# A change to a kernel

A Trainium2 kernel in raw Bass. Each change is traced through the code before it is run; then its result is given, and at the end why.

## The inputs

From the reference program:

~~~python
D_MODEL = 1024
BATCH = 1
SEQ = 512
DEPTH = 2
HEAD_DIM = 64
N_NSA_HEADS = 4
N_SSD_HEADS = 8
N_FOX_HEADS = 4
D_NSA = N_NSA_HEADS * HEAD_DIM
D_SSD = N_SSD_HEADS * HEAD_DIM
D_FOX = N_FOX_HEADS * HEAD_DIM
D_MIX = D_NSA + D_SSD + D_FOX
NSA_N_KV_TENSORS = 6
NSA_CMP_BLOCK = 32
NSA_CMP_STRIDE = 16
NSA_SLC_BLOCK = 64
NSA_TOP_N = 16
NSA_WINDOW = 512
NSA_Q_BLOCK = 64
SSD_GROUPS = 2
SSD_D_STATE = 64
SSD_CONV = 4
SSD_CHUNK = 128
SSD_CONV_DIM = D_SSD + 2 * SSD_GROUPS * SSD_D_STATE
FOX_Q_BLOCK = 128
D_FF = 2816
N_EXPERTS = 8
TOP_K = 2
MOE_BLOCK = 128
N_DENSE = (DEPTH + 1) // 2
N_MOE = DEPTH // 2
RMS_EPS = 1e-6
IN_SIZES = (D_NSA, NSA_N_KV_TENSORS * HEAD_DIM, 3 * N_NSA_HEADS,
            D_SSD, SSD_CONV_DIM, N_SSD_HEADS,
            D_FOX, D_FOX, D_FOX, N_FOX_HEADS)
D_IN = sum(IN_SIZES)
kernel_name = 'hybrid_nsa_ssd_fox_moe_block'
~~~

The reference program's inputs, by name, type and shape:

~~~text
x: float32 [1, 512, 1024]
attn_norm: float32 [2, 1024]
w_in: float32 [2, 1024, 2712]
nsa_q_norm: float32 [2, 64]
nsa_k_norm: float32 [2, 64]
nsa_cmp_pe_k: float32 [2, 32, 64]
nsa_cmp_pe_v: float32 [2, 32, 64]
nsa_cmp_w_k: float32 [2, 2048, 64]
nsa_cmp_w_v: float32 [2, 2048, 64]
ssd_conv_w: float32 [2, 4, 768]
ssd_conv_b: float32 [2, 768]
ssd_dt_bias: float32 [2, 8]
ssd_a_log: float32 [2, 8]
ssd_d: float32 [2, 8]
ssd_norm: float32 [2, 512]
fox_q_norm: float32 [2, 64]
fox_k_norm: float32 [2, 64]
fox_f_bias: float32 [2, 4]
w_out: float32 [2, 1024, 1024]
ffn_norm: float32 [2, 1024]
ffn_w1: float32 [1, 1024, 2816]
ffn_w3: float32 [1, 1024, 2816]
ffn_w2: float32 [1, 2816, 1024]
moe_router: float32 [1, 1024, 8]
moe_w1: float32 [1, 8, 1024, 2816]
moe_w3: float32 [1, 8, 1024, 2816]
moe_w2: float32 [1, 8, 2816, 1024]
~~~

## The kernel

This version passes the check below. Parts that the changes do not touch are left out, as marked.

~~~python
import concourse.bass as bass
from concourse import mybir
from concourse.alu_op_type import AluOpType as ALU
F32 = mybir.dt.float32
F32R = mybir.dt.float32r
BF16 = mybir.dt.bfloat16
I32 = mybir.dt.int32
ACT = mybir.ActivationFunctionType
AX = mybir.AxisListType
P = 128
DEPTH = 2
SEQ = 512
DM = 1024
NT = SEQ // P
KT = DM // P
HD = 64
NQ = 4
NF = 4
NS = 8
D_IN = 2712
D_FF = 2816
NE = 8
CMP_BLK, CMP_STRIDE = 32, 16
NC = (SEQ - CMP_BLK) // CMP_STRIDE + 1
EPS = 1e-6
TINY = 1.1754943508222875e-38
NEG = -1e30
BIG_ID = 1 << 20
C_Q, C_KV, C_G, C_Z, C_XBC, C_DT = 0, 256, 640, 652, 1164, 1932
N_XBC = 768
N_TOK = D_IN - N_XBC
O_DT = C_XBC
O_QF = O_DT + NS
O_KF = O_QF + 256
O_VF = O_KF + 256
O_FF = O_VF + 256
W_IN = [(C_XBC, 384, True, 0), (C_XBC + 384, 384, True, 3),
        (C_DT, 390, False, O_DT), (C_DT + 390, 390, False, O_DT + 390),
        (0, 388, False, 0), (388, 388, False, 388), (776, 388, False, 776)]
NW_IN = len(W_IN)
WO_N = 256
NW_OUT = DM // WO_N
WBUF = 392
XM = N_XBC // P
TURNS = [(t, half) for t in range(NT) for half in range(2)]
FFC = 256
NCH = D_FF // FFC
FK = FFC // P
NB = 2
HALVES = SEQ // (NB * P)
NSEG = NE * HALVES
DENSE_ITEMS = HALVES
MOE_ITEMS = 12
assert MOE_ITEMS >= 2 * SEQ // (NB * P) + NE - 1
PAIR = 2 * NCH
START = 4
SLOTS = NE * SEQ
R_CW, R_CB, R_QN, R_KN, R_QF, R_KF, R_PE = 0, 24, 30, 31, 32, 33, 34
NR = R_PE + CMP_BLK
N_PARAMS = 14
NCR = 2 * NF + 2
def build_program(nc, x, attn_norm, w_in, nsa_q_norm, nsa_k_norm, pe_k, pe_v, w_ck, w_cv,
# ... lines 63 to 66 left out
    def place(name, shape, dtype=F32, at=None):
        size = mybir.dt.size(dtype)
        for n in shape[1:]:
            size *= n
        size += -size % 32
        start = top[0] if at is None else at
        if at is None:
            top[0] += size
        else:
            region_end[0] = max(region_end[0], start + size)
        return nc.alloc_sbuf_tensor_at("b_" + name, shape, dtype, offset=start), start + size
    region_end = [0]
    def fixed(name, shape, dtype=F32):
        return place(name, shape, dtype)[0]
# ... lines 81 to 99 left out
    g_row = fixed("g_row", [P, DM])
# ... lines 101 to 155 left out
    XH, o = place("XH", [P, NT, DM], at=base)
# ... lines 157 to 238 left out
    bank = [nc.alloc_psum_tensor(f"bank{n}", [P, 512], F32) for n in range(8)]
    h_rows = nc.dram_tensor("h_rows", (SEQ, DM), F32).ap()
    slot_rows = nc.dram_tensor("slot_rows", (SLOTS + NB * P, 2), I32).ap()
    mix_sems = []
    def sem(name):
        mix_sems.append(nc.alloc_semaphore(name))
        return mix_sems[-1]
    x_loaded = [sem(f"x_loaded{i}") for i in range(NT)]
    x_again = [sem(f"x_again{i}") for i in range(NT)]
    wraw_loaded = [sem(f"wraw_loaded{i}") for i in range(2)]
    (grow_loaded, params_loaded, wcmp_loaded, router_loaded, stored) = map(
        sem, ("grow_loaded", "params_loaded", "wcmp_loaded", "router_loaded", "stored"))
# ... lines 251 to 275 left out
    f_hi, f_lo, f_used2 = sem("f_hi"), sem("f_lo"), sem("f_used2")
# ... lines 277 to 282 left out
    slots_taken = sem("slots_taken")
    x_stacked, part_out, part_sum, y_step = sem("x_stacked"), sem("part_out"), sem("part_sum"), sem("y_step")
    def keep(name):
        return nc.alloc_semaphore(name)
    clearing, pool_past = keep("clearing"), keep("pool_past")
    setup_done, setup_dve, layer_done, layer_go = keep("setup_done"), keep("setup_dve"), keep("layer_done"), keep("layer_go")
    pool_done, w0_loaded = keep("pool_done"), keep("w0_loaded")
    scattered, slots_loaded, x_gathered, y_added = (keep("scattered"), keep("slots_loaded"), keep("x_gathered"),
                                                    keep("y_added"))
    units = []
    for j, (_, w, channels, off) in enumerate(W_IN):
        for m in range(w // P if channels else NT):
            units.append((j, m, channels, off, w))
# ... lines 296 to 299 left out
    NU = len(att)
# ... lines 301 to 303 left out
    def x_bank(i, kk):
        return 6 + kk % 2 if isinstance(i, int) else 7
# ... lines 306 to 309 left out
    def x_rows(t, src):
        return src[t * P:(t + 1) * P, :]
    def bc(ap, *shape):
        return ap.to_broadcast([P, *shape])
# ... lines 314 to 324 left out
    dense2 = ffn_w2.rearrange("l (k p) n -> p (l k) n", p=P)
    moe2 = moe_w2.rearrange("l e (k p) n -> p (l e k) n", p=P)
    block_cm = nc.Block()
    block = block_cm.__enter__()
    @block.sync
    def _(sp):
        def load_x(layer, dst, sems):
            with sp.If(layer < 1):
                for t in range(NT):
                    sp.dma_start(dst[:, t, :], x_rows(t, x)).then_inc(sems[t], 16)
                sp.nop()
            with sp.Else():
                for t in range(NT):
                    sp.dma_start(dst[:, t, :], x_rows(t, out)).then_inc(sems[t], 16)
                sp.nop()
        def load_ffn(w13, w2, n, c, s, krow, frow, parts=(0, 1, 2)):
            for part in parts:
                if n is not None:
                    sp.wait_ge(f_lo, n * 3 + (part - 5 + START))
                if part == 2:
                    sp.dma_start(f_w2[:, s], w2[:, bass.ds(frow + c * FK, FK), :]).then_inc(f_loaded[s][2], 16)
                else:
                    ks, rows = slice(part * KT // 2, (part + 1) * KT // 2), krow(part)
                    for i in range(2):
                        sp.dma_start(f_w13[:, s, ks, i, :], w13[i][:, rows, bass.ds(c * FFC, FFC)]).then_inc(
                            f_loaded[s][part], 16)
        def for_layer(layer, expert, body):
            with sp.If(layer < 1):
                body(dense13, dense2, lambda part: slice(part * KT // 2, (part + 1) * KT // 2), 0)
                sp.nop()
            with sp.Else():
                body(moe13, moe2, lambda part: bass.ds(expert * KT + part * KT // 2, KT // 2), expert * (NCH * FK))
                sp.nop()
        def load_w0(layer):
            col, w = W_IN[0][:2]
            sp.dma_start(w_raw[:, 0, :, 0:w], w_in_v[:, layer * KT:(layer + 1) * KT, col:col + w]
                         ).then_inc(w0_loaded, 16)
        with sp.Fori(0, depth) as layer:
            load_x(layer, XH, x_loaded)
            sp.dma_start(g_row[:], attn_norm[bass.ds(layer, 1), :].partition_broadcast(P)).then_inc(grow_loaded, 16)
            for j, (col, w, _, _) in enumerate(W_IN):
                if j >= 2:
                    sp.wait_ge(w_lo_done, j - 1)
                if j == 0:
                    with sp.If(layer < 1):
                        load_w0(0)
                        sp.nop()
# ... lines 372 to 374 left out
                if j == 0:
# ... lines 376 to 391 left out
                    assert len(small) == N_PARAMS
                    sp.wait_ge(setup_done, 1)
                    for dst, src in small:
                        sp.dma_start(dst, src).then_inc(params_loaded, 16)
                    sp.dma_start(slot_v, first_slots[:]).then_inc(router_loaded, 16)
            sp.wait_ge(unit_done, len(units))
            sp.dma_start(wcT[0:HD], w_ck_v[:, bass.ds(layer * CMP_BLK, CMP_BLK), :]).then_inc(wcmp_loaded, 16)
            sp.dma_start(wcT[HD:P], w_cv_v[:, bass.ds(layer * CMP_BLK, CMP_BLK), :]).then_inc(wcmp_loaded, 16)
            sp.wait_ge(h_ready, NT)
            sp.dma_start(g_row[:], ffn_norm[bass.ds(layer, 1), :].partition_broadcast(P)).then_inc(grow_loaded, 16)
            for n in range(NW_OUT):
                j = NW_IN + n
# ... lines 404 to 417 left out
            for t in range(NT):
                sp.wait_ge(h_ready, NT + t + 1)
                sp.dma_start(x_rows(t, h_rows), XH[:, t, :]).then_inc(stored, 16)
            sp.wait_ge(stored, 2 * NT * 16)
            sp.wait_ge(unit_done, len(units) + NW_OUT * NT)
            sp.wait_ge(dest_ready, 1)
            if do_ffn:
              def expert_of(i):
                  return sp.value_load(item[0:1, 1, bass.ds(i, 1)], min_val=0, max_val=NE - 1)
              def first_chunk(w13, w2, krow, frow):
                  load_ffn(w13, w2, None, 0, 0, krow, frow, (0, 1))
                  sp.wait_ge(x_gathered, layer * ((DENSE_ITEMS + 1) * 32) + 32)
                  load_ffn(w13, w2, None, 0, 0, krow, frow, (2,))
# ... lines 431 to 435 left out
              with sp.Fori(0, (layer * (MOE_ITEMS - DENSE_ITEMS) + DENSE_ITEMS) // 2) as pair:
                for odd in range(2):
                  tokens = sp.value_load(item[0:1, 2, bass.ds(pair * 2 + odd, 1)], min_val=0, max_val=SEQ)
                  with sp.If(tokens > 0):
                    def chunks(w13, w2, krow, frow):
                        n = pair * PAIR + odd * NCH
                        load_ffn(w13, w2, n + 1, 1, (odd + 1) % 2, krow, frow)
                        with sp.Fori(1, NCH // 2) as two:
                            load_ffn(w13, w2, n + two * 2, two * 2, odd, krow, frow)
                            load_ffn(w13, w2, n + two * 2 + 1, two * 2 + 1, 1 - odd, krow, frow)
                        load_ffn(w13, w2, n + NCH - 1, NCH - 1, odd, krow, frow)
                    def chunk_0(w13, w2, krow, frow):
                        load_ffn(w13, w2, pair * PAIR + (odd + 1) * NCH, 0, 1 - odd, krow, frow)
                    for_layer(layer, expert_of(pair * 2 + odd), chunks)
                    for_layer(layer, expert_of(pair * 2 + odd + 1), chunk_0)
                    sp.nop()
                  sp.nop()
            sp.wait_ge(layer_done, (layer + 1) * 3)
            sp.sem_inc(clearing, 1)
            if depth == 2:
                with sp.If(layer < 1):
                    load_w0(1)
                    sp.nop()
            sp.wait_ge(pool_done, layer + 1)
            sp.sem_inc(clearing, 1)
            sp.sem_clear(range(mix_sems[0].num, mix_sems[-1].num + 1))
            sp.sem_inc(layer_go, 1)
    @block.gpsimd
    def _(pool):
        def step(ins, count=[0]):
            count[0] += 1
            ins.then_inc(setup_dve, 1)
            pool.wait_ge(setup_dve, count[0])
# ... lines 469 to 479 left out
        for dst, fill in ((cmp_b, NEG), (cmp_01, 0.0)):
# ... lines 481 to 507 left out
        nc.gpsimd.memset(item[:, 1:3, :].bitcast(F32), 0.0)
        step(nc.gpsimd.iota(n_items[:], [[0, 1]], base=DENSE_ITEMS, channel_multiplier=0))
        nc.gpsimd.iota(item[:, 0, 0:DENSE_ITEMS], [[NB, DENSE_ITEMS]], base=0, channel_multiplier=0)
        step(nc.gpsimd.iota(item[:, 2, 0:DENSE_ITEMS], [[0, DENSE_ITEMS]], base=NB * P, channel_multiplier=0))
        nc.gpsimd.nop().then_inc(setup_done, 1)
        pool.dma_start(h_rows[0:P, 0:32], minus_half[:]).then_inc(y_added, 16)
        pool.wait_ge(y_added, 16)
        with pool.Fori(0, depth) as layer:
            n_step = [0]
            def link(ins):
                n_step[0] += 1
                ins.then_inc(pool_step, 1)
                pool.wait_ge(pool_step, n_step[0])
            def power(dst, src, n, wait, count, done, rows=P):
                pool.wait_ge(wait, count)
                nc.gpsimd.tensor_tensor(dst, src, minus_half[0:rows, 0:n], ALU.pow).then_inc(done, 1)
            for t in range(NT):
                power(rs_x[:, t:t + 1], ss_x[:, t:t + 1], 1, ms_ready, t + 1, rs_ready)
            pool.wait_ge(w_hi_done, 1)
            w0 = W_IN[0][1]
            nc.gpsimd.tensor_tensor(w_lo[:, 0, :, 0:w0], w_raw[:, 0, :, 0:w0], w_hi[:, 0, :, 0:w0].bitcast(F32),
                                    ALU.subtract).then_inc(w_lo_done, 1)
            pool.wait_ge(h_ready, NT)
            pool.wait_ge(proj_out, unit_of[3][-1] + 1)
            nc.gpsimd.tensor_tensor(sq_f, proj[:, :, O_QF:O_QF + 512], proj[:, :, O_QF:O_QF + 512],
# ... lines 533 to 552 left out
                def v(t):
                    return t[:].rearrange("p (h d) -> p h d", h=NS)
# ... lines 555 to 589 left out
            def fetch_slots(i):
                n = layer * (DENSE_ITEMS + 1) + i + 1
                blk = pool.value_load(item[0:1, 0, bass.ds(i, 1)], min_val=0, max_val=SLOTS // P)
                pool.dma_start(slots_next[:], slot_v[:, bass.ds(blk, NB), :]).then_inc(slots_loaded, 16)
                pool.wait_ge(slots_loaded, n * 16)
                pool.sem_inc(pool_past, 1)
            def gather():
                for b in range(NB):
                    pool.indirect_dma_start(xblk[:, b, :], None, h_rows,
                                            bass.IndirectOffsetOnAxis(slots_next[:, b, 0:1], 0),
                                            bounds_check=SEQ - 1, oob_is_err=False).then_inc(x_gathered, 16)
            if do_ffn:
# ... lines 602 to 604 left out
              with pool.Fori(0, layer * (MOE_ITEMS - DENSE_ITEMS) + DENSE_ITEMS) as i:
                tokens = pool.value_load(item[0:1, 2, bass.ds(i, 1)], min_val=0, max_val=SEQ)
                with pool.If(tokens > 0):
# ... lines 608 to 612 left out
                    for b in range(2):
                        pool.wait_ge(y_out[b], i + 1 + START)
                    pool.sem_inc(pool_past, 1)
                    for b in range(NB):
                        pool.indirect_dma_start(out, bass.IndirectOffsetOnAxis(slots[:, b, 0:1], 0), y_sb[:, b, :], None,
                                                bounds_check=SEQ - 1, oob_is_err=False, compute_op=ALU.add
                                                ).then_inc(y_added, 16)
                    pool.nop()
                pool.nop()
              items = pool.value_load(n_items[0:1, 0:1], min_val=1, max_val=MOE_ITEMS)
              pool.wait_ge(y_added, (layer * DENSE_ITEMS + items) * 32 + 16)
              pool.wait_ge(x_gathered, (layer * (DENSE_ITEMS + 1) + items + 1) * 32)
              pool.sem_inc(pool_past, 1)
            nc.gpsimd.iota(first_slots[:, 0:NT, 0], [[0, NT]], base=BIG_ID, channel_multiplier=0)
            link(nc.gpsimd.memset(first_slots[:, 0:NT, 1].bitcast(F32), 0.0))
            pool.sem_inc(pool_done, 1)
            pool.wait_ge(layer_go, layer + 1)
            pool.nop()
    @block.tensor
    def _(pe):
        mm, tr = nc.tensor.matmul, nc.tensor.transpose
        def three(dst, ah, al, bh, bl, start, stop):
            mm(dst, ah, bh, start=start, stop=False)
            mm(dst, ah, bl, start=False, stop=False)
            return mm(dst, al, bh, start=False, stop=stop)
        pe.wait_ge(setup_done, 1)
        with pe.Fori(0, depth) as layer:
            n_xt, n_step = [0], [0]
            def finish(ins):
                n_step[0] += 1
                ins.then_inc(pe_step, 1)
                pe.wait_ge(pe_step, n_step[0])
            def transpose_tokens(src, ready, read=xt_lo):
                for t, half in TURNS:
                    n = n_xt[0]
                    if half == 0:
                        pe.wait_ge(h_ready, ready + t + 1)
                    if n >= 4:
                        pe.wait_ge(read, n - 3)
                    for j in range(4):
                        k = 4 * half + j
                        last = tr(bank[xt_bank[n % 4]][:, j * P:(j + 1) * P], src[:, t, k * P:(k + 1) * P], ident[:])
                    last.then_inc(xt_done, 1)
                    n_xt[0] += 1
# ... lines 657 to 686 left out
            def one_transpose(parts, with_lo=False):
                n = n_tr[0]
                if n >= 4:
                    pe.wait_ge(*read_by[n - 4])
                elif n == 2:
                    pe.wait_ge(proj_out, len(units))
                for dst, src, rows in parts(bank[n % 4]):
                    last = tr(dst, src, ident[0:rows, 0:rows])
                last.then_inc(tr_done, 1)
                n_tr[0] += 1
                n_lo[0] += with_lo
                read_by.append((tr_lo, n_lo[0]) if with_lo else (tr_out, n_tr[0]))
# ... lines 699 to 780 left out
            def turn(u):
                pe.wait_ge(exp_done, u + 1)
                for j in range(att[u][1] + 1):
                    last = tr(bank[2 + u % 2][:, tile[j]], prob[:, u % 3, tile[j]], ident[:])
                last.then_inc(pT_done, 1)
            def weigh(u):
                g, i, h, _, vcol, place_ = att[u]
                pe.wait_ge(pT_out_act if by_act[u] else pT_out_dve, nth_out[u])
                if u == first_of[g] and g >= 2:
                    pe.wait_ge(o_read, g - 1)
                for j in range(i + 1):
                    last = mm(bank[6 + g % 2][:, place_:place_ + HD], probT[:, u % 2, tile[j]],
                              proj[:, j, vcol:vcol + HD], start=j == 0, stop=j == i)
                last.then_inc(o_done, 1)
            def cmp_scores(i):
                if i == 0:
                    pe.wait_ge(kcT_lo, 1)
                else:
                    pe.wait_ge(o_read, NT + i)
                for h in range(NQ):
                    o_ = bank[4][:, 256 + 32 * h:256 + 32 * (h + 1)]
                    mm(o_, q_n[:, h, tile[i]], kcT[:, 0, :], start=True, stop=False)
                    mm(o_, q_n[:, h, tile[i]], kcT[:, 1, :], start=False, stop=False)
                    last = mm(o_, ident_b[:], cmp_b[:, i, :], start=False, stop=True)
                last.then_inc(c_scores, 1)
            def cmp_turn(i):
                pe.wait_ge(c_prob, i + 1)
                for h in range(NQ):
                    last = tr(bank[4][0:NC, tile[h]], p_cmp[:, h, 0:NC], ident[:])
                last.then_inc(cT_done, 1)
            def cmp_weigh(i):
                pe.wait_ge(cT_out, i + 1)
                for h in range(NQ):
                    last = mm(bank[4][:, h * HD:(h + 1) * HD], pT_cmp[:, h, :], vc[:], start=True, stop=True)
                last.then_inc(c_out, 1)
# ... lines 816 to 864 left out
            if do_ffn:
# ... lines 866 to 881 left out
              def work(pair, odd, nb, small=False):
                  i = pair * 2 + odd
                  base_n = pair * PAIR + odd * NCH
                  def up(s, b, ks):
                      for k in ks:
                          if b and small:
                              both = xT_hi[:, k, b, :]
                              mm(bank[4 + b][:], both, f_w13_hi[:, s, k, :, :], start=k == 0, stop=False)
                              last = mm(bank[4 + b][:], both, f_w13_lo[:, s, k, :, :], start=False, stop=k == KT - 1)
                              continue
                          last = three(bank[4 + b][:], xT_hi[:, k, b, :], xT_lo[:, k, b, :],
                                       f_w13_hi[:, s, k, :, :], f_w13_lo[:, s, k, :, :], k == 0, k == KT - 1)
                      return last
# ... lines 895 to 907 left out
                  def turn_g(n):
                      for b in range(nb):
                          pe.wait_ge(gu_ready[b], n + 1 + START)
                      for b in range(nb):
                          for k in range(FK):
                              at = (b * FK + k) * P
                              n_ = HD if b and small else P
                              last = tr(bank[6][:, at:at + n_], gate_up[0:n_, b, k * P:(k + 1) * P], ident[0:n_, 0:n_])
                      last.then_inc(gT_done, 1)
                  def chunk(c, s, first_=False, second=False, final=False):
                      n = base_n + c
                      if first_:
                          pe.wait_ge(x_lo, (i + 1) * (KT // 2))
                      pe.wait_ge(f_lo, n * 3 + 1 + START)
                      if not first_:
                          pe.wait_ge(gu_ready[0], n + START)
                      up(s, 0, range(0, KT // 2))
                      if not first_:
                          turn_g(n - 1)
                      pe.wait_ge(f_lo, n * 3 + 2 + START)
                      last = up(s, 0, range(KT // 2, KT))
                      last.then_inc(h13_done[0], 1)
                      if nb == 2:
                          if not first_:
                              pe.wait_ge(gu_ready[1], n + START)
                          elif small:
                              pe.wait_ge(x_stacked, i + 1)
# ... lines 935 to 937 left out
                      if not first_:
                          pe.wait_ge(gT_lo_done, n)
                          if second:
                              for b in range(2):
                                  pe.wait_ge(y_out[b], i + START)
                          pe.wait_ge(f_lo, n * 3 + START)
                          down(1 - s, 0, second, False)
                          down(1 - s, 1, second, False).then_inc(f_used2, 1)
# ... lines 946 to 955 left out
                  pe.wait_ge(gT_lo_done, n + 1)
                  pe.wait_ge(f_lo, n * 3 + 3 + START)
                  down(odd, 0, False, True)
                  turn_x(i + 1, 3)
# ... lines 960 to 965 left out
              with pe.Fori(0, (layer * (MOE_ITEMS - DENSE_ITEMS) + DENSE_ITEMS) // 2) as pair:
                for odd in range(2):
# ... lines 968 to 978 left out
                  pe.nop()
            pe.sem_inc(layer_done, 1)
            pe.wait_ge(layer_go, layer + 1)
            pe.nop()
    @block.scalar
    def _(act):
        fn = nc.scalar.activation
        act.wait_ge(setup_done, 1)
        with act.Fori(0, depth) as layer:
            n_xt = [0]
            def heads(dst):
                for t, half in TURNS:
                    n = n_xt[0]
                    act.wait_ge(xt_done, n + 1)
                    fn(dst[:, 4 * half:4 * half + 4, t * P:(t + 1) * P],
                       bank[xt_bank[n % 4]][:].rearrange("p (k q) -> p k q", k=4), ACT.Copy).then_inc(xt_hi, 1)
                    n_xt[0] += 1
            def split_hi(j):
                s = j % 2
                w = W_IN[j][1] if j < NW_IN else WO_N
                if j == 0:
                    act.wait_ge(w0_loaded, (layer + 1) * 16)
                else:
                    act.wait_ge(wraw_loaded[s], (j + 1) // 2 * 16)
                if NW_IN <= j < NW_IN + 2:
                    act.wait_ge(mixed, 9)
                elif j >= NW_IN + 2:
                    act.wait_ge(unit_done, len(units) + (j - NW_IN - 1) * NT)
                elif j >= 2:
                    act.wait_ge(unit_done, unit_of[j - 2][-1] + 1)
                src = w_raw[:, s, :, 0:w] if j < NW_IN else wo_raw[:, s]
                fn(w_hi[:, s, :, 0:w], src, ACT.Copy).then_inc(w_hi_done, 1)
            def move_units(j):
                for u in unit_of[j]:
                    _, m, channels, off, w = units[u]
                    act.wait_ge(unit_done, u + 1)
                    if channels:
                        fn(xbcT[:, off + m, 3:3 + SEQ], bank[2 + u % 4][:], ACT.Copy).then_inc(proj_out, 1)
                    else:
                        fn(proj[:, m, off:off + w], bank[2 + u % 4][:, 0:w], ACT.Copy).then_inc(proj_out, 1)
            for t in range(NT):
                act.wait_ge(x_loaded[t], 16)
                fn(h_tok[:, t, :], XH[:, t, :], ACT.Square, accum_out=ss_x[:, t:t + 1]).then_inc(x_squared, 1)
            split_hi(0)
            heads(hT_hi)
            split_hi(1)
            move_units(0)
            split_hi(2)
            move_units(1)
            split_hi(3)
            for m in range(XM):
                act.wait_ge(conv_done, m + 1)
# ... lines 1031 to 1045 left out
            n_tr = [0]
            def take(dst, rows):
                n = n_tr[0]
                act.wait_ge(tr_done, n + 1)
                fn(dst, bank[n % 4][0:rows, :], ACT.Copy).then_inc(tr_out, 1)
                n_tr[0] += 1
            def take_head(dst, gain, both):
                n = n_tr[0]
                act.wait_ge(tr_done, n + 1)
                if both:
                    fn(dst[HD:P], bank[n % 4][0:HD, :], ACT.Copy, scale=gain[0:HD])
                fn(dst[0:HD], bank[n % 4][0:HD, :], ACT.Copy, scale=gain[0:HD]).then_inc(tr_out, 1)
                n_tr[0] += 1
            for c in range(NT):
# ... lines 1060 to 1082 left out
            def square_y(c):
                act.wait_ge(y_gated, c + 1)
                if c:
                    act.wait_ge(y_squared, c)
                fn(y_sq[:], XH[:, c, 256:768], ACT.Square, accum_out=ss_y[:, c:c + 1]).then_inc(y_squared, 1)
            for c in range(NT):
                act.wait_ge(ssd_diff, c + 1)
# ... lines 1090 to 1095 left out
            def exps(u):
                g, i, h, keys, _, _ = att[u]
                n = (i + 1) * P
                act.wait_ge(max_ready, u + 1)
                if u >= 3:
                    act.wait_ge(pT_done, u - 2)
                total = sum_f[:, i, h:h + 1] if keys is None else sum_n[:, i, h, keys - 3:keys - 2]
                fn(prob[:, u % 3, 0:n], bank[s_bank[u % 3]][:, 0:n], ACT.Exp, bias=neg_max[:, u % 8:u % 8 + 1],
                   accum_out=total).then_inc(exp_done, 1)
# ... lines 1105 to 1134 left out
            for t in range(NT):
                act.wait_ge(res_added, (NW_OUT - 1) * NT + t + 1)
                fn(XH[:, t, :], x_new[:, t, :], ACT.Square, accum_out=ss_x[:, t:t + 1]).then_inc(x_squared, 1)
            with act.If(layer > 0):
                heads(hT_f)
# ... lines 1140 to 1142 left out
            if do_ffn:
              act.wait_ge(dest_ready, 1)
              act.sem_inc(y_out[0], START)
              def split(n, which, s, parts, nb=0):
                  for part in parts:
                      act.wait_ge(f_loaded[s][part], (which + 1) * (16 if part == 2 else 32))
                      if part == 0:
                          if not isinstance(n, int):
                              act.wait_ge(h13_done[nb - 1], n - 1 + START)
                      if part == 2:
                          if not isinstance(n, int):
                              act.wait_ge(f_used2, n - 1 + START)
                          else:
                              act.wait_ge(stored, 2 * NT * 16)
                          fn(f_w2_hi[:, s], f_w2[:, s], ACT.Copy).then_inc(f_hi, 1)
                      else:
                          ks = slice(part * KT // 2, (part + 1) * KT // 2)
                          fn(f_w13_hi[:, s, ks].rearrange("p k a n -> p (k a n)"),
                             f_w13[:, s, ks].rearrange("p k a n -> p (k a n)"), ACT.Copy).then_inc(f_hi, 1)
              def heads_x(i, kk):
                  act.wait_ge(x_tr, i * (KT // 2) + kk + 1)
                  fn(xT_hi[:, 2 * kk:2 * kk + 2].rearrange("p k b q -> p (k b q)"), bank[x_bank(i, kk)][:], ACT.Copy
                     ).then_inc(x_hi, 1)
              def work(pair, odd, nb, small=False):
                  i = pair * 2 + odd
                  base_n = pair * PAIR + odd * NCH
                  def turned(n):
                      act.wait_ge(gT_done, n + 1 + START)
                      act.wait_ge(f_used2, n + START)
                      whole = 1 if small else nb
                      last = fn(gT_hi[:, 0:whole].rearrange("p b k q -> p (b k q)"), bank[6][:, 0:whole * FFC], ACT.Copy)
                      if small:
                          last = fn(gT_hi[:, 1, :, 0:HD], bank[6][:, FFC:2 * FFC].rearrange("p (k q) -> p k q", k=FK)[:, :, 0:HD],
                                    ACT.Copy)
                      last.then_inc(gT_hi_done, 1)
                  def silu_of(n, b):
                      act.wait_ge(h13_done[b], n + 1 + START)
                      act.wait_ge(gu_ready[b], n + START)
                      if b and small:
                          fn(part_up[:], bank[4 + b][HD:P, :], ACT.Copy).then_inc(part_out, 1)
                          act.wait_ge(part_sum, n + 1)
                          fn(silu[0:HD, b, :], part_up[:, 0:FFC], ACT.Silu).then_inc(silu_out[b], 1)
                          return
                      fn(silu[:, b, :], bank[4 + b][:, 0:FFC], ACT.Silu).then_inc(silu_out[b], 1)
                  def chunk(c, s, which, final=False):
                      n = base_n + c
                      if not isinstance(c, int) or c:
                          turned(n - 1)
                      split(n + 1, which, 1 - s, (0,), nb)
                      silu_of(n, 0)
                      split(n + 1, which, 1 - s, (1,))
                      if nb == 2:
                          silu_of(n, 1)
                      if not final:
                          split(n + 1, which, 1 - s, (2,))
                  def slot_count(c):
                      return pair * NCH + (odd * NCH + c) // 2
# ... lines 1200 to 1211 left out
                  split(n + 1, slot_count(NCH), 1 - odd, (2,))
                  act.wait_ge(f_used2, n + 1 + START)
                  act.wait_ge(y_added, (layer * DENSE_ITEMS + i) * 32 + 16)
                  act.wait_ge(slots_taken, i + 1)
                  for b in range(1 if small else nb):
# ... lines 1217 to 1220 left out
                  last.then_inc(y_out[0], 1)
                  if not small:
                      act.sem_inc(part_out, NCH)
                  if nb == 1:
                      act.sem_inc(silu_out[1], NCH)
                  act.nop()
              split(0, 0, 0, (0,))
              for kk in range(KT // 2):
                  heads_x(0, kk)
              split(0, 0, 0, (1, 2))
              with act.Fori(0, (layer * (MOE_ITEMS - DENSE_ITEMS) + DENSE_ITEMS) // 2) as pair:
                for odd in range(2):
                  tokens = act.value_load(item[0:1, 2, bass.ds(pair * 2 + odd, 1)], min_val=0, max_val=SEQ)
                  with act.If(tokens > P):
                      with act.If(tokens > P + HD):
                          work(pair, odd, 2)
                      with act.Else():
# ... lines 1238 to 1243 left out
                  act.nop()
            act.sem_inc(layer_done, 1)
            act.wait_ge(layer_go, layer + 1)
            act.nop()
    @block.vector
    def _(dve):
        tt, ts, stt = nc.vector.tensor_tensor, nc.vector.tensor_scalar, nc.vector.scalar_tensor_tensor
        copy, total = nc.vector.tensor_copy, nc.vector.tensor_reduce
        dve.wait_ge(setup_done, 1)
        with dve.Fori(0, depth) as layer:
            n_step, n_xt = [0], [0]
            def link(ins):
                n_step[0] += 1
                ins.then_inc(dve_step, 1)
                dve.wait_ge(dve_step, n_step[0])
            def mean(ss, n, done):
                ts(ss, ss, 1.0 / n, EPS, ALU.mult, ALU.add).then_inc(done, 1)
            def remainders(before=lambda t: None):
                for t, half in TURNS:
                    if half == 0:
                        before(t)
                    n = n_xt[0]
                    at = (slice(None), slice(4 * half, 4 * half + 4), slice(t * P, (t + 1) * P))
                    dve.wait_ge(xt_hi, n + 1)
                    tt(hT_lo[at], bank[xt_bank[n % 4]][:].rearrange("p (k q) -> p k q", k=4), hT_hi[at].bitcast(F32),
                       ALU.subtract).then_inc(xt_lo, 1)
                    n_xt[0] += 1
            def split_lo(j):
                s = j % 2
                w = W_IN[j][1] if j < NW_IN else WO_N
                dve.wait_ge(w_hi_done, j + 1)
                src = w_raw[:, s, :, 0:w] if j < NW_IN else wo_raw[:, s]
                tt(w_lo[:, s, :, 0:w], src, w_hi[:, s, :, 0:w].bitcast(F32), ALU.subtract
                   ).then_inc(w_lo_done, 1)
            def conv(m):
                dve.wait_ge(proj_out, m + 1)
                for tap in range(3, -1, -1):
                    w_ = cols[:, R_CW + tap * 6 + m:R_CW + tap * 6 + m + 1]
                    if tap == 3:
                        link(ts(xcT[:, m, :], xbcT[:, m, 3:3 + SEQ], w_, cols[:, R_CB + m:R_CB + m + 1], ALU.mult, ALU.add))
                    else:
                        ins = stt(xcT[:, m, :], xbcT[:, m, tap:tap + SEQ], w_, xcT[:, m, :], ALU.mult, ALU.add)
                        if tap:
                            link(ins)
                ins.then_inc(conv_done, 1)
            link(nc.vector.memset(xbcT[:, :, 0:3], 0.0))
            def mean_of(t, before):
                dve.wait_ge(x_squared, before + t + 1)
                mean(ss_x[:, t:t + 1], DM, ms_ready)
            def h_of(t):
                dve.wait_ge(rs_ready, t + 1)
                dve.wait_ge(x_loaded[t], 16)
                stt(h_tok[:, t, :], XH[:, t, :], rs_x[:, t:t + 1], g_row[:], ALU.mult, ALU.mult).then_inc(h_ready, 1)
            mean_of(0, 0)
            mean_of(1, 0)
            dve.wait_ge(grow_loaded, 16)
            h_of(0)
            mean_of(2, 0)
            mean_of(3, 0)
            remainders(lambda t: h_of(t + 1) if t + 1 < NT else None)
            dve.wait_ge(w_lo_done, 1)
            split_lo(1)
# ... lines 1306 to 1366 left out
            n_take = [NT + 1]
            def take_lo(dst, src, gain, both):
                dve.wait_ge(tr_out, n_take[0] + 1)
                b = bank[n_take[0] % 4]
                if both:
                    link(stt(dst[0:HD], b[0:HD, :], gain[0:HD], src[0:HD].bitcast(F32), ALU.mult, ALU.subtract))
                    copy(dst[HD:P], dst[0:HD].bitcast(F32)).then_inc(tr_lo, 1)
                else:
                    stt(dst[HD:P], b[0:HD, :], gain[0:HD], src[0:HD].bitcast(F32), ALU.mult, ALU.subtract
                        ).then_inc(tr_lo, 1)
                n_take[0] += 1
# ... lines 1378 to 1385 left out
            def by_head(ap):
                return ap.rearrange("p (h d) -> p h d", h=NS)
# ... lines 1388 to 1392 left out
            for c in range(NT):
# ... lines 1394 to 1437 left out
                dve.wait_ge(z_ready, 1)
                tt(XH[:, c, 256:768], y_t[:], proj[:, c, z_col], ALU.mult).then_inc(y_gated, 1)
            dve.wait_ge(y_squared, NT)
            mean(ss_y[:], 512, y_ms)
# ... lines 1442 to 1445 left out
                def heads_of(ap):
                    return ap.rearrange("p (h d) -> p h d", h=NQ)
# ... lines 1448 to 1510 left out
                for g in range(2 * NT):
                    if u == last_of[g] + 4:
                        finalize(g)
            split_lo(NW_IN)
            remainders()
            split_lo(NW_IN + 1)
            dve.wait_ge(grow_loaded, 32)
            def h2_of(t):
                dve.wait_ge(rs_ready, NT + t + 1)
                stt(XH[:, t, :], x_new[:, t, :], rs_x[:, t:t + 1], g_row[:], ALU.mult, ALU.mult).then_inc(h_ready, 1)
            for n in range(NW_OUT):
                for t in range(NT):
                    v = n * NT + t
# ... lines 1524 to 1539 left out
                def rlink(ins):
                    r_step[0] += 1
                    ins.then_inc(route_step, 1)
                    dve.wait_ge(route_step, r_step[0])
# ... lines 1544 to 1575 left out
                def along_items(ap):
                    return bc(ap.unsqueeze(1), NSEG, NSEG)
# ... lines 1578 to 1593 left out
            if do_ffn:
              dve.wait_ge(dest_ready, 1)
              for s_ in (f_lo, *gu_ready, y_out[1]):
                  dve.sem_inc(s_, START)
              def split(n, s, parts):
                  for part in parts:
                      dve.wait_ge(f_hi, n * 3 + part + 1)
                      if part == 2:
                          tt(f_w2_lo[:, s], f_w2[:, s], f_w2_hi[:, s].bitcast(F32), ALU.subtract).then_inc(f_lo, 1)
                      else:
                          ks = slice(part * KT // 2, (part + 1) * KT // 2)
                          flat = "p k a n -> p (k a n)"
                          tt(f_w13_lo[:, s, ks].rearrange(flat), f_w13[:, s, ks].rearrange(flat),
                             f_w13_hi[:, s, ks].bitcast(F32).rearrange(flat), ALU.subtract).then_inc(f_lo, 1)
              def remainders_x(i, kk):
                  dve.wait_ge(x_hi, i * (KT // 2) + kk + 1)
                  tt(xT_lo[:, 2 * kk:2 * kk + 2].rearrange("p k b q -> p (k b q)"), bank[x_bank(i, kk)][:],
                     xT_hi[:, 2 * kk:2 * kk + 2].bitcast(F32).rearrange("p k b q -> p (k b q)"), ALU.subtract
                     ).then_inc(x_lo, 1)
              def work(pair, odd, nb, small=False):
                  i = pair * 2 + odd
                  base_n = pair * PAIR + odd * NCH
                  def turned(n):
                      dve.wait_ge(gT_hi_done, n + 1)
                      whole = 1 if small else nb
                      last = tt(gT_lo[:, 0:whole].rearrange("p b k q -> p (b k q)"), bank[6][:, 0:whole * FFC],
                                gT_hi[:, 0:whole].bitcast(F32).rearrange("p b k q -> p (b k q)"), ALU.subtract)
                      if small:
                          last = tt(gT_hi[:, 1, :, HD:P],
                                    bank[6][:, FFC:2 * FFC].rearrange("p (k q) -> p k q", k=FK)[:, :, 0:HD],
                                    gT_hi[:, 1, :, 0:HD].bitcast(F32), ALU.subtract)
                      last.then_inc(gT_lo_done, 1)
                  def gate(n, b):
                      if b and small:
                          dve.wait_ge(part_out, n + 1)
                          tt(part_up[:], bank[4 + b][0:HD, :], part_up[:], ALU.add).then_inc(part_sum, 1)
                          dve.wait_ge(silu_out[b], n + 1)
                          dve.wait_ge(gT_done, n + START)
                          tt(gate_up[0:HD, b, :], silu[0:HD, b, :], part_up[:, FFC:2 * FFC], ALU.mult
                             ).then_inc(gu_ready[b], 1)
                          return
                      dve.wait_ge(silu_out[b], n + 1)
                      dve.wait_ge(gT_done, n + START)
                      tt(gate_up[:, b, :], silu[:, b, :], bank[4 + b][:, FFC:2 * FFC], ALU.mult).then_inc(gu_ready[b], 1)
                  def chunk(c, s, final=False):
                      n = base_n + c
                      if not isinstance(c, int) or c:
                          turned(n - 1)
                      split(n + 1, 1 - s, (0,))
                      gate(n, 0)
                      split(n + 1, 1 - s, (1,))
                      if nb == 2:
                          gate(n, 1)
                      if not final:
                          split(n + 1, 1 - s, (2,))
# ... lines 1649 to 1653 left out
                  dve.wait_ge(slots_loaded, (layer * (DENSE_ITEMS + 1) + i + 1) * 16)
                  dve.wait_ge(y_added, (layer * DENSE_ITEMS + i) * 32 + 16)
                  copy(slots[:], slots_next[:]).then_inc(slots_taken, 1)
                  with dve.Fori(1, NCH // 2) as two:
                      chunk(two * 2, odd)
                      chunk(two * 2 + 1, 1 - odd)
                  chunk(NCH - 1, odd, final=True)
                  n = base_n + NCH - 1
                  remainders_x(i + 1, 0)
                  remainders_x(i + 1, 1)
                  turned(n)
                  remainders_x(i + 1, 2)
                  remainders_x(i + 1, 3)
                  split(n + 1, 1 - odd, (2,))
                  dve.wait_ge(f_used2, n + 1 + START)
                  for b in range(1 if small else nb):
                      last = ts(y_sb[:, b, 512:DM], bank[2 * b + 1][:], slots[:].bitcast(F32)[:, b, 1:2], None, ALU.mult)
                  if small:
                      dve.wait_ge(y_out[0], i + 1 + START)
                      for half in range(2):
                          y_ = y_sb[0:HD, 1, half * 512:(half + 1) * 512]
                          last = tt(y_, bank[2 + half][0:HD, :], y_, ALU.add)
                      last.then_inc(y_step, 1)
                      dve.wait_ge(y_step, i + 1)
                      last = ts(y_sb[0:HD, 1, :], y_sb[0:HD, 1, :], slots[:].bitcast(F32)[0:HD, 1, 1:2], None, ALU.mult)
                  last.then_inc(y_out[1], 1)
                  if not small:
                      for s_, by in ((x_stacked, 1), (part_sum, NCH), (y_step, 1)):
                          dve.sem_inc(s_, by)
                  if nb == 1:
                      dve.sem_inc(gu_ready[1], NCH)
                  dve.nop()
              split(0, 0, (0,))
              for kk in range(KT // 2):
                  remainders_x(0, kk)
              split(0, 0, (1, 2))
              with dve.Fori(0, (layer * (MOE_ITEMS - DENSE_ITEMS) + DENSE_ITEMS) // 2) as pair:
                for odd in range(2):
                  tokens = dve.value_load(item[0:1, 2, bass.ds(pair * 2 + odd, 1)], min_val=0, max_val=SEQ)
                  with dve.If(tokens > P):
                      with dve.If(tokens > P + HD):
                          work(pair, odd, 2)
                      with dve.Else():
# ... lines 1697 to 1707 left out
_INS = ['x', 'attn_norm', 'w_in', 'nsa_q_norm', 'nsa_k_norm', 'nsa_cmp_pe_k', 'nsa_cmp_pe_v', 'nsa_cmp_w_k',
# ... lines 1709 to 1711 left out
def kernel(**inputs):
# ... lines 1713 to 1718 left out
    for name in _INS:
# ... lines 1720 to 1723 left out
        args.append(nc.dram_tensor(f"in_{name}_dram", a.shape, _mybir.dt.from_np(a.dtype), kind="ExternalInput").ap())
    args.append(nc.dram_tensor("out_0_dram", (SEQ, DM), _mybir.dt.float32, kind="ExternalOutput").ap())
# ... lines 1726 to 1729 left out
~~~

## The check

Each version is built for the chip and then run in the instruction-level simulator with its race detector on. The run must end, and the outputs must be finite and agree with the reference within bounds. A version can fail by a data race, a semaphore race, a deadlock, NaN or inf, wrong values, a read of memory that it has not written, or a refusal by the build. The simulator fills memory that was never written with NaN and refuses most reads of bytes that still belong to an earlier tile. The race detector takes semaphore waits and drains, with what follows from them, as order. Queue order serves between TensorE's matmuls and transposes, except in the row-tile case below; on another engine it does not order a compute instruction's write after an earlier compute instruction's read, whatever the distance. It also counts as data races, when nothing orders them, two engines on one PSUM bank and 32-partition quadrant, reads included; two matmuls from different row tiles of one tiling mode into one bank and quadrant; and two Pool instructions in which different Q7 cores both read or both write the same 16 partitions, the cores being counted from each operand's start partition. A wait on an engine's compute instruction covers its earlier compute instructions. Most reads of SBUF or PSUM bytes last written under another tensor's name are refused, padding included.

## Change 1, to the kernel above

~~~diff
--- before.py
+++ after.py
@@ -286,7 +286,8 @@
         return nc.alloc_semaphore(name)
     clearing, pool_past = keep("clearing"), keep("pool_past")
     setup_done, setup_dve, layer_done, layer_go = keep("setup_done"), keep("setup_dve"), keep("layer_done"), keep("layer_go")
-    pool_done, w0_loaded = keep("pool_done"), keep("w0_loaded")
+    pool_done, w0_loaded, g0_loaded = keep("pool_done"), keep("w0_loaded"), keep("g0_loaded")
+    rows_sent = keep("rows_sent")
     scattered, slots_loaded, x_gathered, y_added = (keep("scattered"), keep("slots_loaded"), keep("x_gathered"),
                                                     keep("y_added"))
     units = []
@@ -328,10 +329,12 @@
     block = block_cm.__enter__()
     @block.sync
     def _(sp):
-        def load_x(layer, dst, sems):
+        def load_x(layer, dst, sems, with_gains=False):
             with sp.If(layer < 1):
                 for t in range(NT):
                     sp.dma_start(dst[:, t, :], x_rows(t, x)).then_inc(sems[t], 16)
+                    if t == 0 and with_gains:
+                        load_g0(0)
                 sp.nop()
             with sp.Else():
                 for t in range(NT):
@@ -359,9 +362,10 @@
             col, w = W_IN[0][:2]
             sp.dma_start(w_raw[:, 0, :, 0:w], w_in_v[:, layer * KT:(layer + 1) * KT, col:col + w]
                          ).then_inc(w0_loaded, 16)
+        def load_g0(layer):
+            sp.dma_start(g_row[:], attn_norm[layer:layer + 1, :].partition_broadcast(P)).then_inc(g0_loaded, 16)
         with sp.Fori(0, depth) as layer:
-            load_x(layer, XH, x_loaded)
-            sp.dma_start(g_row[:], attn_norm[bass.ds(layer, 1), :].partition_broadcast(P)).then_inc(grow_loaded, 16)
+            load_x(layer, XH, x_loaded, True)
             for j, (col, w, _, _) in enumerate(W_IN):
                 if j >= 2:
                     sp.wait_ge(w_lo_done, j - 1)
@@ -451,10 +455,12 @@
                     sp.nop()
                   sp.nop()
             sp.wait_ge(layer_done, (layer + 1) * 3)
+            sp.wait_ge(rows_sent, layer + 1)
             sp.sem_inc(clearing, 1)
             if depth == 2:
                 with sp.If(layer < 1):
                     load_w0(1)
+                    load_g0(1)
                     sp.nop()
             sp.wait_ge(pool_done, layer + 1)
             sp.sem_inc(clearing, 1)
@@ -511,7 +517,6 @@
         step(nc.gpsimd.iota(item[:, 2, 0:DENSE_ITEMS], [[0, DENSE_ITEMS]], base=NB * P, channel_multiplier=0))
         nc.gpsimd.nop().then_inc(setup_done, 1)
         pool.dma_start(h_rows[0:P, 0:32], minus_half[:]).then_inc(y_added, 16)
-        pool.wait_ge(y_added, 16)
         with pool.Fori(0, depth) as layer:
             n_step = [0]
             def link(ins):
@@ -523,6 +528,7 @@
                 nc.gpsimd.tensor_tensor(dst, src, minus_half[0:rows, 0:n], ALU.pow).then_inc(done, 1)
             for t in range(NT):
                 power(rs_x[:, t:t + 1], ss_x[:, t:t + 1], 1, ms_ready, t + 1, rs_ready)
+            pool.wait_ge(y_added, 16)
             pool.wait_ge(w_hi_done, 1)
             w0 = W_IN[0][1]
             nc.gpsimd.tensor_tensor(w_lo[:, 0, :, 0:w0], w_raw[:, 0, :, 0:w0], w_hi[:, 0, :, 0:w0].bitcast(F32),
@@ -619,6 +625,7 @@
                                                 ).then_inc(y_added, 16)
                     pool.nop()
                 pool.nop()
+              pool.sem_inc(rows_sent, 1)
               items = pool.value_load(n_items[0:1, 0:1], min_val=1, max_val=MOE_ITEMS)
               pool.wait_ge(y_added, (layer * DENSE_ITEMS + items) * 32 + 16)
               pool.wait_ge(x_gathered, (layer * (DENSE_ITEMS + 1) + items + 1) * 32)
@@ -983,7 +990,6 @@
     @block.scalar
     def _(act):
         fn = nc.scalar.activation
-        act.wait_ge(setup_done, 1)
         with act.Fori(0, depth) as layer:
             n_xt = [0]
             def heads(dst):
@@ -1016,10 +1022,15 @@
                         fn(xbcT[:, off + m, 3:3 + SEQ], bank[2 + u % 4][:], ACT.Copy).then_inc(proj_out, 1)
                     else:
                         fn(proj[:, m, off:off + w], bank[2 + u % 4][:, 0:w], ACT.Copy).then_inc(proj_out, 1)
+            with act.If(layer > 0):
+                split_hi(0)
+                act.nop()
             for t in range(NT):
                 act.wait_ge(x_loaded[t], 16)
                 fn(h_tok[:, t, :], XH[:, t, :], ACT.Square, accum_out=ss_x[:, t:t + 1]).then_inc(x_squared, 1)
-            split_hi(0)
+            with act.If(layer < 1):
+                split_hi(0)
+                act.nop()
             heads(hT_hi)
             split_hi(1)
             move_units(0)
@@ -1224,10 +1235,10 @@
                   if nb == 1:
                       act.sem_inc(silu_out[1], NCH)
                   act.nop()
-              split(0, 0, 0, (0,))
+              split(0, 0, 0, (0, 1))
               for kk in range(KT // 2):
                   heads_x(0, kk)
-              split(0, 0, 0, (1, 2))
+              split(0, 0, 0, (2,))
               with act.Fori(0, (layer * (MOE_ITEMS - DENSE_ITEMS) + DENSE_ITEMS) // 2) as pair:
                 for odd in range(2):
                   tokens = act.value_load(item[0:1, 2, bass.ds(pair * 2 + odd, 1)], min_val=0, max_val=SEQ)
@@ -1249,7 +1260,6 @@
     def _(dve):
         tt, ts, stt = nc.vector.tensor_tensor, nc.vector.tensor_scalar, nc.vector.scalar_tensor_tensor
         copy, total = nc.vector.tensor_copy, nc.vector.tensor_reduce
-        dve.wait_ge(setup_done, 1)
         with dve.Fori(0, depth) as layer:
             n_step, n_xt = [0], [0]
             def link(ins):
@@ -1296,7 +1306,7 @@
                 stt(h_tok[:, t, :], XH[:, t, :], rs_x[:, t:t + 1], g_row[:], ALU.mult, ALU.mult).then_inc(h_ready, 1)
             mean_of(0, 0)
             mean_of(1, 0)
-            dve.wait_ge(grow_loaded, 16)
+            dve.wait_ge(g0_loaded, (layer + 1) * 16)
             h_of(0)
             mean_of(2, 0)
             mean_of(3, 0)
@@ -1514,7 +1524,7 @@
             split_lo(NW_IN)
             remainders()
             split_lo(NW_IN + 1)
-            dve.wait_ge(grow_loaded, 32)
+            dve.wait_ge(grow_loaded, 16)
             def h2_of(t):
                 dve.wait_ge(rs_ready, NT + t + 1)
                 stt(XH[:, t, :], x_new[:, t, :], rs_x[:, t:t + 1], g_row[:], ALU.mult, ALU.mult).then_inc(h_ready, 1)
@@ -1664,7 +1674,6 @@
                   turned(n)
                   remainders_x(i + 1, 2)
                   remainders_x(i + 1, 3)
-                  split(n + 1, 1 - odd, (2,))
                   dve.wait_ge(f_used2, n + 1 + START)
                   for b in range(1 if small else nb):
                       last = ts(y_sb[:, b, 512:DM], bank[2 * b + 1][:], slots[:].bitcast(F32)[:, b, 1:2], None, ALU.mult)
@@ -1677,16 +1686,17 @@
                       dve.wait_ge(y_step, i + 1)
                       last = ts(y_sb[0:HD, 1, :], y_sb[0:HD, 1, :], slots[:].bitcast(F32)[0:HD, 1, 1:2], None, ALU.mult)
                   last.then_inc(y_out[1], 1)
+                  split(n + 1, 1 - odd, (2,))
                   if not small:
                       for s_, by in ((x_stacked, 1), (part_sum, NCH), (y_step, 1)):
                           dve.sem_inc(s_, by)
                   if nb == 1:
                       dve.sem_inc(gu_ready[1], NCH)
                   dve.nop()
-              split(0, 0, (0,))
+              split(0, 0, (0, 1))
               for kk in range(KT // 2):
                   remainders_x(0, kk)
-              split(0, 0, (1, 2))
+              split(0, 0, (2,))
               with dve.Fori(0, (layer * (MOE_ITEMS - DENSE_ITEMS) + DENSE_ITEMS) // 2) as pair:
                 for odd in range(2):
                   tokens = dve.value_load(item[0:1, 2, bass.ds(pair * 2 + odd, 1)], min_val=0, max_val=SEQ)
~~~

### Trace

**1. The hunks, in order.**
- Semaphores: `g0_loaded` and `rows_sent`, both from `keep`.
- `load_x`: optional `load_g0(0)` after the first x tile, layer 0 only.
- `load_g0`: DMA of `attn_norm` to `g_row`, incrementing `g0_loaded`; replaces the load on `grow_loaded`.
- SP layer end: a wait on `rows_sent`, plus `load_g0(1)`.
- Pool: `wait_ge(y_added, 16)` moves into the loop behind the powers; `rows_sent` is incremented after the item loop.
- ACT: `setup_done` wait removed; `split_hi(0)` before the squares in layer 1, after them in layer 0; first FFN split takes parts (0, 1) before `heads_x`.
- DVE: `setup_done` wait removed; `g0_loaded` for `h_of`, `grow_loaded` 16 for `h2_of`; the first split mirrors ACT.
- DVE item end: next item's `split(n + 1, 1 - odd, (2,))` goes behind the `y_out[1]` increment.

**2. New semaphores and the range clear.** `sem_clear(range(mix_sems[0].num, ...))` spans the `sem` names. The new names come from `keep`, beside `w0_loaded`, so a count of 16 per layer survives: 16 in layer 0, 32 in layer 1. `(layer + 1) * 16` matches.

**3. `g_row`.** Does the early layer-1 load overwrite gains still read? The last printed reader is `h2_of`, which increments `h_ready`. SP has passed `sp.wait_ge(h_ready, NT + t + 1)` for t = 3, hence 8, before `load_g0(1)`. The `ffn_norm` load stands behind `h_ready` 4, after all `h_of` reads. `grow_loaded` now gets one load per layer, so 16 is complete. `load_g0` is defined before `load_x` is called. Closed.

**4. `rows_sent`.** Pool adds one per layer; SP waits for 1, then 2. Can Pool be held by SP? Its item loop needs `y_out`, which comes from ACT and DVE, and SP has already issued every FFN load. Pool's second increment is behind `layer_go`. No cycle. Both increments are under `do_ffn`; its definition is left out.

**5. Moved `y_added` wait.** The DMA writes part of `h_rows`. SP's later stores to those rows need order. Pool now waits 16 before `w_lo`, whose `w_lo_done` increment DVE waits for with `dve.wait_ge(w_lo_done, 1)`. DVE later produces `h_ready` 5 to 8, and SP stores behind them. In layer 1 the count is already beyond 16. Closed.

**6. Removed setup waits.** ACT first reads `XH`, guarded by `x_loaded`, and writes `h_tok` and `ss_x`; `split_hi(0)` reads `w_raw` behind `w0_loaded`. DVE first clears three columns of `xbcT`, then waits for `x_squared`. `h_of` needs `rs_ready`, which Pool raises after its setup. ACT's `heads` needs `xt_done` from PE, which kept `pe.wait_ge(setup_done, 1)`. Constants read later are therefore ordered. Whether setup scratch overlaps `h_tok` or the `xbcT` margin is in left-out lines; nothing printed shows it.

**7. `split_hi(0)` in layer 1.** One of the two Ifs runs per layer, so `w_hi_done` still gets one increment. ACT is past `layer_go`, so old `w_hi` readers are finished. Pool waits for the powers first and then `w_hi_done`; ACT's order serves both.

**8. Part 1 before `heads_x`.** `f_hi` still goes 1, 2, 3 and `f_lo` likewise. `first_chunk` issues parts (0, 1) before its `x_gathered` wait, so ACT cannot block there. In layer 1 that load stands behind SP's waits on `stored` 128, `unit_done` and `dest_ready`, so there ACT's `f_loaded[0][1]` wait brings the same order for the overlaid bytes. PE's waits use counts, which do not change.

**9. Moved DVE split: progress.** For item 0, n = 10: the split waits for `f_hi` 36 and writes `f_w2_lo[:, 1]`. ACT still raises that `f_hi` before its own `f_used2` wait. PE's printed wait for the final chunk is `f_lo` n*3 + 3 + START = 37, real value 33, so it does not need the moved increment 36. SP's part-2 load for chunk 11 asks for 3*11 + 1 = 34, real value 30, already supplied. The write to `f_w2_lo` now follows `f_used2` n + 1, later than needed. No deadlock; later items follow the same counts.

**10. Moved DVE split: the last item.** The final split raises `f_lo`, and `f_lo` lies inside the cleared range since `keep` names start after it (its declaration is left out, but per-layer counts starting again at START show a clear). Which wait covers that increment? Before, the split preceded `last.then_inc(y_out[1], 1)`; Pool waits for `y_out[b]`, raises `pool_done`, and SP clears after it. A wait on the y instruction covered the earlier split. Now the split follows it, so `y_out`, `rows_sent` and `pool_done` all cover only DVE work up to the y instruction.

**11. Could another wait cover it?** PE would wait for that `f_lo` only in a next item, which does not exist. SP's waits use lower values. What remains is DVE's `layer_done`, in left-out lines; ACT and PE print `sem_inc(layer_done, 1)` with no wait before it. The three `sem_inc` calls and the nop after the split are sequencer work. The Trainium skill's PSUM page says that the sequencer only waits for earlier instructions to be dispatched, so an increment on a trailing nop is no completion signal. The kernel's own habit agrees: Pool closes its last memset with `link(...)` before `pool.sem_inc(pool_done, 1)`.

**12. A counter-reading.** The check says that a wait on an engine's compute instruction covers its earlier compute instructions. If a bare `sem_inc` counts as such an instruction, `layer_done` 3 orders the split before the clear and this closes. The same reading decides whether overlaid bytes of `f_w2` are free for the layer-1 loads; the overlay is left out.

**13. Weighing.** All other places close by counts or by waits that follow from others. The exposed spot is the last `f_lo` increment against `sem_clear`, where its only engine-completion cover was moved away. The forecast is a semaphore race, with a pass nearly as likely if `layer_done` counts as cover.

Verdict before the run: it fails with a semaphore race (chance of passing: 47 in 100).

### Result

The version failed with a semaphore race.

~~~text
SemaphoreRace: SP (I-1214) clears semaphore 205:f_lo from 73 to 0 but is not ordered after these increments of it, which may then land after it:
  DVE (I-9949) (incremented it to 73)
~~~

## Trying a fix

Step 10 found it: DVE I-9949, the moved split of layer 0's last item, raises `f_lo` to START + 23 * 3 = 73, and SP I-1214 clears it. A DVE wait for that increment, before the likely left-out `layer_done` increment, also orders the `f_w2` read.

~~~diff
--- before.py
+++ after.py
@@ -1693,4 +1693,5 @@
                   if nb == 1:
                       dve.sem_inc(gu_ready[1], NCH)
+                  dve.wait_ge(f_lo, n * 3 + 6 + START)
                   dve.nop()
               split(0, 0, (0, 1))
~~~

With n = 21 the new wait asks for 63 + 6 + 4 = 73, the full count, so DVE reaches its `layer_done` increment only after the split has ended. Only DVE's own earlier instructions raise `f_lo`, so it cannot deadlock; skipped items add neither increments nor a wait. The remaining risk is a second fault behind the first, for example setup scratch under the early `h_tok` or `xbcT` writes. Chance of passing: 86 in 100.

The patched version passed the check.

The run confirms that the simulator reports no race on the paths it took with these inputs; the patched version was not run on a chip. It cures the fault: DVE now waits for the increment itself. The wait stands in each item, though only a layer's last needs it, and gives up DVE's run-ahead past the split. That it precedes DVE's `layer_done`, and that "skipped items add neither increments nor a wait", rest on left-out DVE lines.

## Why change 1 failed

The check's rule decides: a clear must be ordered after each earlier increment of the semaphore, and a wait on an engine's compute instruction covers, of that engine's compute instructions, only that one and earlier ones. Before the change Pool's wait for `y_out[1]` covered the split, and `pool_done` carried that order to SP.

The Trainium skill's PSUM page says that the sequencer waits only for dispatch, so a chip may let the increment land after the clear, and layer 1 would start one count high.

The trace in hindsight. The forecast before the run named the real cause: steps 10 and 11 found no completion cover for the moved increment. Step 10 is false in "its declaration is left out": `f_hi, f_lo, f_used2 = sem("f_hi"), sem("f_lo"), sem("f_used2")` is printed, so membership in the cleared range needed no inference. The numbers 36, 37, 34 and 128 recount. Step 12's doubt is settled for the increment: whatever the left-out DVE lines hold, they gave no cover until a wait for `f_lo` stood in front of them. Whether `f_w2` shares bytes with layer 1 loads stays unsettled, as its placement is not printed. `load_w0(1)` and `load_g0(1)` stand before the `pool_done` wait; the patched version's wait precedes them only through DVE's unprinted `layer_done` increment.

To carry over. When an instruction moves behind the increment that other engines wait for, recheck which wait now covers its own increments before a range clear, above all on the last item, where no later trip waits for them.
